# A change to a kernel

A Trainium2 kernel in raw Bass. Each change is traced through the code before it is run; then its result is given, and at the end why.

## The inputs

From the reference program:

~~~python
D_MODEL = 1024
BATCH = 1
SEQ = 1024
DEPTH = 1
DEC_BATCH = 1
DEC_SEQ = 512
PAST_LEN = 128
D_MIX = D_MODEL
HEAD_DIM = 64
CONV_W = 3 * D_MIX // 8
FOURIER_W = D_MIX // 4
SGU_W = D_MIX - CONV_W - FOURIER_W
CONV_HEADS = CONV_W // HEAD_DIM
FOURIER_GROUPS = FOURIER_W // HEAD_DIM
SGU_HEADS = SGU_W // HEAD_DIM
CONV_K = 3
CHUNK = 128
IN_W = 3 * CONV_W + FOURIER_W + 2 * SGU_W
SPLITS = (CONV_W, 2 * CONV_W, 3 * CONV_W, 3 * CONV_W + FOURIER_W, 3 * CONV_W + FOURIER_W + SGU_W)
N_EXPERTS = 16
CAPACITY_FACTOR = 2
D_EXPERT = D_MODEL
N_MOD = 6
EPS = 1e-6
kernel_name = 'hybrid_parallel_conv_fourier_sgu_ec_moe_encoder'
_drawn_inputs = setup_inputs
def setup_inputs(seed: int = 0) -> dict:
    key = jax.random.key(seed)
    ks = jax.random.split(key, 24)
    nrm = jax.random.normal
    f32 = jnp.float32
    return {
        'x_prompt': nrm(ks[0], (BATCH, SEQ, D_MODEL), f32),
        'x_sample': nrm(ks[1], (DEC_BATCH, DEC_SEQ, D_MODEL), f32),
        'c_prompt': nrm(ks[2], (BATCH, D_MODEL), f32),
        'c_sample': nrm(ks[3], (DEC_BATCH, D_MODEL), f32),
        'w_ada': nrm(ks[4], (DEPTH, D_MODEL, N_MOD * D_MODEL), f32) * (0.5 * D_MODEL ** -0.5),
        'b_ada': nrm(ks[5], (DEPTH, N_MOD * D_MODEL), f32) * 0.02,
        'g_mix': 1.0 + 0.02 * nrm(ks[6], (DEPTH, D_MODEL), f32),
        'w_in': nrm(ks[7], (DEPTH, D_MODEL, IN_W), f32) * D_MODEL ** -0.5,
        'conv_w': nrm(ks[8], (DEPTH, CONV_K, CONV_W), f32) * CONV_K ** -0.5,
        'g_sgu': 1.0 + 0.02 * nrm(ks[9], (DEPTH, SGU_W), f32),
        'w_spatial': nrm(ks[10], (DEPTH, SGU_HEADS, CHUNK, CHUNK), f32) * CHUNK ** -0.5,
        'b_spatial': 1.0 + 0.02 * nrm(ks[11], (DEPTH, SGU_HEADS, CHUNK), f32),
        'g_grp': 1.0 + 0.02 * nrm(ks[12], (DEPTH, D_MIX), f32),
        'w_out': nrm(ks[13], (DEPTH, D_MIX, D_MODEL), f32) * D_MIX ** -0.5,
        'g_ffn': 1.0 + 0.02 * nrm(ks[14], (DEPTH, D_MODEL), f32),
        'w_router': nrm(ks[15], (DEPTH, D_MODEL, N_EXPERTS), f32) * D_MODEL ** -0.5,
        'w_gate': nrm(ks[16], (DEPTH, N_EXPERTS, D_MODEL, D_EXPERT), f32) * D_MODEL ** -0.5,
        'w_up': nrm(ks[17], (DEPTH, N_EXPERTS, D_MODEL, D_EXPERT), f32) * D_MODEL ** -0.5,
        'w_down': nrm(ks[18], (DEPTH, N_EXPERTS, D_EXPERT, D_MODEL), f32) * D_EXPERT ** -0.5,
        'g_final': 1.0 + 0.02 * nrm(ks[19], (D_MODEL,), f32),
    }
def setup_inputs(seed=0):
    import zlib
    import numpy as np
    out = dict(_drawn_inputs(seed))
    spreads = {}
    factors = {'g_mix': 5.952,
     'g_sgu': 8.0,
     'b_spatial': 8.0,
     'g_grp': 8.0,
     'g_ffn': 8.0,
     'g_final': 2.829}
    for name, (base, spread) in spreads.items():
        noise = np.random.default_rng([zlib.crc32(name.encode()), seed]).standard_normal(out[name].shape)
        drawn = base * np.exp(spread * noise) if base else spread * noise
        out[name] = __import__('jax').numpy.asarray(drawn.astype(out[name].dtype))
    for name, factor in factors.items():
        out[name] = (out[name] * factor).astype(out[name].dtype)
    return out
~~~

## The kernel

This version passes the check below. Parts that the changes do not touch are left out, as marked.

~~~python
import numpy as np
import concourse.bass as bass
from concourse import mybir
P = 128
D = 1024
KB = D // P
W = (1024, 512)
BASE = (0, W[0])
TOK = sum(W)
NT = TOK // P
GT = 4
GW = GT * P
NG = tuple(w // GW for w in W)
TL = tuple(w // P for w in W)
T0 = (0, TL[0])
CONV_W, FOUR_W, SGU_W = 384, 256, 384
HD = 64
# ... lines 18 to 21 left out
NE = 16
CAP_P, CAP_S = 2 * W[0] // NE, 2 * W[1] // NE
CAP = CAP_P + CAP_S
CAPS = (CAP_P, CAP_S)
# ... lines 26 to 31 left out
SPL = 6
FB = D // P
N_EARLY = 2
FIN_GROUPS = ((0, 2), (2, 5), (5, 8), (8, 12))
F32, F32R, U32 = mybir.dt.float32, mybir.dt.float32r, mybir.dt.uint32
ACT = mybir.ActivationFunctionType
ALU = mybir.AluOpType
# ... lines 39 to 45 stand in the diff
    out, blocks, ada = [], 0, 0
    for i in range(3):
        out += [("zc", i), ("za", i), ("zb", i)]
    out += [("zv", 0), ("zv", 1), ("vt", 0), ("zv", 2), ("vt", 1), ("zf", 0), ("vt", 2), ("zf", 1), ("zu", 0),
            ("ab", 0), ("zu", 1), ("zu", 2)]
    if s:
        return out
    mixed = []
    for step in out:
        mixed.append(step)
        if step[0] in COL:
            blocks += 1
            for _ in range(0 if blocks < 3 else 2 if blocks < 17 else 4):
                mixed.append(("ada", ada))
                ada += 1
    assert ada == N_ADA * KB
    return mixed
FIRST = (("zc", 0), ("za", 0))
def weight_stream():
    out = []
    for s in range(2):
        for kind, i in z_steps(s):
# ... lines 68 to 77 left out
def bank_events():
# ... lines 79 to 86 left out
    def x_blocks(s, g, first, end):
        for b in range(first, end):
            job("hT", s, g, b)
    def router_blocks(s, t):
        for half in range(2):
# ... lines 92 to 112 left out
    for s in range(2):
        for n, (kind, i) in enumerate(z_steps(s)):
# ... lines 115 to 136 left out
            if s and n == AFF_STEP:
                for g in range(NG[0]):
                    job("aff", 0, g)
# ... lines 140 to 142 left out
        for name in ("even", "odd"):
            for fb in range(2):
                opened(name, s, fb)
            for fb in range(2):
                filled(name, s, fb)
        for t in range(TL[s]):
            if t >= 2:
# ... lines 150 to 156 stand in the diff
                    opened("out", s, t, k, h)
                for h in range(2):
                    filled("out", s, t, k, h)
            if t == 0:
                job("ssq", s)
            if t >= 2:
                job("lg", s, t - 2)
# ... lines 164 to 177 left out
    for g in range(NG[1]):
        job("aff", 1, g)
# ... lines 180 to 197 left out
    home, before, user, now_open, left = {}, {}, {}, set(), {b: -1 for b in range(8)}
# ... lines 199 to 215 left out
        half = s // 2
# ... lines 217 to 228 left out
def encoder_kernel(nc, a, y_p, y_s):
    K = 1024
    base = (nc.sbuf_base + 63) // 64 * 64
    def at(name, offset, shape, dt=F32):
        return nc.alloc_sbuf_tensor_at(name, [P] + shape, dt, offset=base + int(offset))
    def pair(name, offsets, shape, dt=F32):
        return [at(f"{name}{s}", offsets[s] * K, shape(W[s]), dt) for s in range(2)]
    hT = pair("hT", (0, 32), lambda w: [2, KB, w], F32R)
    Yhl = pair("Yhl", (0, 32), lambda w: [w // GW, KB, 2, GW], F32R)
# ... lines 238 to 244 left out
    xg = pair("xg", (128, 0), lambda w: [w // GW, GT, D])
    ht_a = [[at(f"ht_a{s}{n}", o * K, [GW]) for n, o in enumerate(offs)] for s, offs in enumerate(((160, 162), (176, 178)))]
    ht_d = [[at(f"ht_d{s}{n}", o * K, [GW]) for n, o in enumerate(offs)] for s, offs in enumerate(((164, 166), (196, 162)))]
# ... lines 248 to 252 left out
    vF = pair("vF", (150, 92), lambda w: [2, GW])
# ... lines 254 to 256 left out
    AB = pair("AB", (168, 168), lambda w: [w // P, 2, 2, P])
    SQ = [pair(f"SQ{k}_", o, lambda w: [w]) for k, o in enumerate(((160, 164), (176, 172), (168, 168)))]
    sqt = [pair(f"sqt{k}_", o, lambda w: [w]) for k, o in enumerate(((164, 166), (180, 174), (172, 170)))]
    wraw = at("wraw", 184 * K, [RS, D])
    svt = at("svt", 196 * K, [GW])
# ... lines 262 to 267 left out
    xr = at("xr", 64 * K, [2, D])
    x2 = at("x2", 72 * K, [2, D])
    h2 = at("h2", 80 * K, [GT, D])
    L = [at("L0", 160 * K, [TL[0], NE]), at("L1", 162 * K, [TL[1], NE])]
    idxu = at("idxu", 160.5 * K, [P], U32)
    lgT = at("lgT", 161 * K, [P])
    vals = at("vals", 161.5 * K, [P])
# ... lines 275 to 281 stand in the diff
    xT = at("xT", 40 * K, [KB, 2 * CAP], F32R)
    hid = at("hid", 52 * K, [FB, 2 * CAP], F32R)
    whi = at("whi", 64 * K, [SPL, KB * CW], F32R)
    wlo = at("wlo", 112 * K, [SPL, KB * CW], F32R)
    gu_l = at("gu_l", 160 * K, [2, 2, CAP])
    gu = at("gu", 163 * K, [2, 2, CAP])
    sg = at("sg", 166 * K, [2, CAP])
# ... lines 289 to 293 left out
    fin = [at(f"fin{t}", o * K, [D]) for t, o in enumerate((32, 36, 0, 4, 8, 12, 16, 20, 24, 28, 64, 68))]
# ... lines 295 to 347 left out
    home, before = bank_plan(events)
# ... lines 349 to 352 left out
    for who in ("act", "dve", "dve_sums", "dve_mod"):
        nth |= {k: n + 1 for n, k in enumerate(k for k in drains if drainer[k] == who)}
# ... lines 355 to 361 left out
    def bank(*key):
        return ps[:, home[key], :]
# ... lines 364 to 417 left out
    sel_ready, wrt_in, exp_in, exp_out, aff_ready, topk_ready, routed = sems(
# ... lines 419 to 449 left out
    with nc.Block() as block:
        @block.sync
        def _(sp):
# ... lines 453 to 568 left out
        def _(pool):
# ... lines 570 to 600 left out
            def scatter(e, copies):
# ... lines 602 to 606 left out
                pool.indirect_dma_start(acc_d, bass.IndirectOffsetOnAxis(ap=iscat[:, 0:1], axis=0), ye[:, 0, :],
                                        None, compute_op=ALU.add).then_inc(scattered, 16)
                pool.indirect_dma_start(acc_d, bass.IndirectOffsetOnAxis(ap=iscat[0:CAP_S, 1:2], axis=0),
                                        ye[0:CAP_S, 1, :], None, compute_op=ALU.add).then_inc(scattered, 16)
# ... lines 611 to 639 left out
            pool.indirect_dma_start(accg[0:CAP_S, 1, :], None, acc_d,
                                    bass.IndirectOffsetOnAxis(ap=iscat[0:CAP_S, 1:2], axis=0)).then_inc(accg_in, 16)
# ... lines 642 to 646 left out
            pool.indirect_dma_start(y_s[0], bass.IndirectOffsetOnAxis(ap=rowy[0:CAP_S, 0:1], axis=0),
                                    ye[0:CAP_S, 1, :], None).then_inc(rows_out, 16)
        @block.scalar
        def _(act):
            n_step, n_split = [0], [0]
            def step(ins):
                ins.then_inc(act_step, 1)
                n_step[0] += 1
            def after_step():
                act.wait_ge(act_step, n_step[0])
            def drain(ins, *key):
                assert drainer[key] == "act"
                ins.then_inc(drained["act"], 1)
# ... lines 660 to 672 left out
            def split_ahead(chunks):
                last = ring_n[chunks[-1]] + SR - 1
                end = len(ring) if ring_n[chunks[0]] >= first_s else first_s
# ... lines 676 to 701 left out
            def hT_drains(s, g, pairs):
                act.wait_ge(gsm_ready, 2 if pairs.stop <= 2 else 4)
                cols = slice(GW * g, GW * (g + 1))
                for i in pairs:
# ... lines 706 to 713 left out
                    drain(act.activation(hT[s][:, 0, 2 * i, cols], tmp, ACT.Copy), "hT", s, g, 2 * i)
                    act.wait_ge(ht_mod, n + 1)
                    act.activation(hT[s][:, 0, 2 * i + 1, cols], ht_d[s][n % 2][:, :], ACT.Copy).then_inc(hT_hi, 1)
            def mixers(s):
# ... lines 718 to 721 left out
                for n, (kind, i) in enumerate(z_steps(s)):
# ... lines 723 to 729 left out
                    for g in range(NG[s]):
                        cols = slice(GW * g, GW * (g + 1))
                        if kind == "zc":
# ... lines 733 to 735 left out
                            drain(act.activation(zc_sb[s][:, cols], bank("zc", s, i, g), ACT.Copy), "zc", s, i, g)
                        if kind == "zf":
                            wait_filled(act, "zf", s, i, g)
                            drain(act.activation(zfT[s][:, i, cols], bank("zf", s, i, g), ACT.Copy), "zf", s, i, g)
                        if kind == "zu":
# ... lines 741 to 744 left out
                            drain(act.activation(Y[s][:, 5 + i, cols], bank("zu", s, i, g), ACT.Gelu_apprx_tanh),
                                  "zu", s, i, g)
                        if kind == "zv":
# ... lines 748 to 751 left out
                            drain(act.activation(vF[s][:, m % 2, :], bank("zv", s, i, g), ACT.Gelu_apprx_tanh),
# ... lines 753 to 755 left out
                    if kind == "ab":
# ... lines 757 to 759 left out
                        for t in range(1, TL[s], 2):
                            wait_filled(act, "ab", s, t)
                            drain(act.activation(AB[s][:, t, :, :, :].rearrange("p a b c -> p (a b c)"),
# ... lines 763 to 773 left out
            def mixers_end(s):
# ... lines 775 to 792 left out
                for fb in range(2):
                    wait_filled(act, "even", s, fb)
                    drain(act.activation(Y[s][:, 3 + fb, half:2 * half], bank("even", s, fb)[:, 0:half], ACT.Copy),
# ... lines 796 to 806 left out
            def h2T_drain(s, t):
                wait_filled(act, "h2T", s, t, 0)
                wait_h2t_free(act, s, t)
                drain(act.activation(h2T[:, 0:GT, :].rearrange("p b n -> p (b n)"), bank("h2T", s, t, 0), ACT.Copy),
                      "h2T", s, t, 0)
            def lg_drain(s, t):
                wait_filled(act, "lg", s, t)
                wait_lgt_free(act, s, t)
                drain(act.activation(lgT[:, :], bank("lg", s, t)[:, 0:P], ACT.Copy), "lg", s, t)
            def residual(s):
                for t in range(TL[s]):
# ... lines 818 to 820 left out
                    for h in range(2):
# ... lines 822 to 824 left out
                        drain(act.activation(x2[:, tt % 2, GW * h:GW * (h + 1)], bank("out", s, t, 0, h), ACT.Copy,
# ... lines 826 to 890 left out
            def final_rsqrt(n):
                first, end = FIN_GROUPS[n]
                act.wait_ge(var_f, n + 1)
                act.activation(rsf[:, first:end], rsf[:, first:end], ACT.Sqrt).then_inc(std_f, 1)
# ... lines 895 to 942 left out
        def _(pe):
# ... lines 944 to 950 left out
            def fill(ins, *key):
                assert events[order[0]] == ("fill", key), (key, events[order[0]])
                order[0] += 1
                ins.then_inc(bank_filled, 1)
            def mm(out, lhsT, rhs, start, stop):
                return pe.matmul(out, lhsT, rhs, start=start, stop=stop, skip_group_check=True)
            def ada_mix(half):
                open_bank("adam", half)
                for k in range(KB):
                    pe.wait_ge(ada_in[KB * half + k], 16)
                    for j in range(4):
                        ins = mm(ada_bank("adam", half)[32 * j:32 * (j + 1), :], silw[:, k, :],
# ... lines 963 to 971 left out
            def ada(c):
# ... lines 973 to 977 left out
                for j in range(4):
                    ins = mm(ada_bank("ada", n)[32 * j:32 * (j + 1), :], silw[:, k, :],
# ... lines 980 to 982 left out
                    if k < KB - 1:
                        ins.then_inc(ada_used, 1)
# ... lines 985 to 997 left out
            def z_first(s, g, i):
# ... lines 999 to 1002 left out
                for k in (2 * i, 2 * i + 1):
                    for kind, b in FIRST:
# ... lines 1005 to 1007 left out
                        for w, h in ((0, 0), (0, 1), (1, 0)):
                            ins = mm(bank(kind, s, b, g), slot_of(c)[:, w, P * k:P * (k + 1)],
# ... lines 1010 to 1012 left out
            def w_in_block(s, kind, i):
# ... lines 1014 to 1016 left out
                for k in range(KB):
                    cols = slice(P * k, P * (k + 1))
                    for w, h in ((0, 0), (0, 1), (1, 0)):
                        for g in range(NG[s]):
                            last = k == KB - 1 and w == 1
                            ins = mm(out[g], slot_of(c)[:, w, cols], hT[s][:, h, k, GW * g:GW * (g + 1)],
# ... lines 1023 to 1025 left out
            def mixers(s):
                for i in range(KB // 2):
                    wait_pair(s, NG[s] - 1, i)
                for n, (kind, i) in enumerate(z_steps(s)):
# ... lines 1030 to 1042 left out
                    else:
                        wait_drained(pe, "zf", s, 1, NG[s] - 1)
                        for t in range(TL[s]):
                            half = TL[s] // 2
                            first = 2 * P * (t % half) + t // half
                            out = open_bank("ab", s, t)
                            for fb in range(2):
                                ins = pe.matmul(out[:, 2 * P * fb:2 * P * (fb + 1)],
# ... lines 1051 to 1061 left out
            def gating(s):
                pe.wait_ge(v_ready, T0[s] + TL[s])
                wait_drained(pe, "wsp", 1)
                for i in range(3):
                    for g in range(NG[s]):
                        out = open_bank("sv", s, i, g)
                        for t in range(GT):
                            for q in range(2):
                                h = 2 * i + q
                                ins = pe.matmul(out[HD * q:HD * (q + 1), P * t:P * (t + 1)],
# ... lines 1072 to 1074 left out
            def sequence_dft(s):
# ... lines 1076 to 1078 left out
                for par, name in enumerate(("even", "odd")):
                    out = [open_bank(name, s, fb) for fb in range(2)]
                    for m in range(tiles * par, tiles * (par + 1)):
# ... lines 1082 to 1084 left out
                        for fb in range(2):
                            for ab in range(2):
                                ins = mm(out[fb][:, 0:half], AB[s][:, m, fb, ab, :],
# ... lines 1088 to 1091 left out
                        if not last:
                            ins.then_inc(dft_used, 1)
            def w_out_tile(s, t):
                tile = slice(P * (t % GT), P * (t % GT + 1))
                for k in NORMS:
# ... lines 1097 to 1102 left out
                    for b in blocks:
                        for y, w in ((0, 0), (0, 1), (1, 0)):
                            for h in range(2):
                                last = b == blocks[-1] and y == 1
                                ins = mm(out[h], Yhl[s][:, t // GT, b, y, tile], wo[:, b, w, GW * h:GW * (h + 1)],
# ... lines 1108 to 1118 left out
            def router_logits(s, t):
                out = open_bank("lg", s, t)
                pe.wait_ge(wrt_in, 16)
                for half in range(2):
                    wait_drained(pe, "h2T", s, t, half)
                    for j in range(GT):
                        ins = mm(out[32 * j:32 * (j + 1), 0:P], silw[:, GT * half + j, :], h2T[:, GT * half + j, :],
# ... lines 1126 to 1139 left out
            def index_columns(s):
                pe.wait_ge(topk_ready, s + 1)
                out = open_bank("idx", s)
                cap = CAPS[s]
                pe.transpose(out[0:cap, 0:NE], vals[0:NE, 0:cap], ident[0:NE, 0:NE])
                fill(pe.transpose(out[:, NE:2 * NE], idxf[0:NE, 0:P], ident[0:NE, 0:NE]), "idx", s)
# ... lines 1146 to 1150 left out
            for n, heads in enumerate((range(4), range(4, N_SGU))):
                out = open_bank("wsp", n)
                for i, h in enumerate(heads):
# ... lines 1154 to 1174 left out
            z_first(0, 1, 3)
            for s in range(2):
                mixers(s)
                gating(s)
                sequence_dft(s)
                for t in range(TL[s]):
                    if t >= 2:
# ... lines 1182 to 1188 stand in the diff
                        pe.wait_ge(sq_added, 5 * (s + 1))
                        pe.wait_ge(ones_set, 1)
                        out = open_bank("ssq", s)
                        for n in range(3 * TL[s]):
                            ins = pe.matmul(out[:, n:n + 1], SQ[n % 3][s][:, P * (n // 3):P * (n // 3 + 1)], ones[:, :],
                                            start=True, stop=True)
                        fill(ins, "ssq", s)
# ... lines 1196 to 1212 left out
            def tokens(e):
                pe.wait_ge(xe_in, e * 32 + 32)
                for k in range(4):
                    for i in range(2):
                        cols = slice(P * (k + 4 * i), P * (k + 4 * i + 1))
                        pe.transpose(ps[:, k, CAP * i:CAP * i + CAP_P], xe[:, 0, cols], ident[:, :])
                    both = ps[:, k, 0:2 * CAP].rearrange("p (a n) -> p a n", a=2)[:, :, CAP_P:CAP]
                    pe.transpose(both, xe[:, 1, P * k:P * (k + 1)], ident[:, :]).then_inc(t_filled, 1)
            def product(out, slot, f):
                for k in range(KB):
                    w = slice(CW * k + P * (f % 2), CW * k + P * (f % 2) + P)
# ... lines 1224 to 1277 left out
        def _(dve):
            n_step, n_split = [0], [0]
            def step(ins):
                ins.then_inc(dve_step, 1)
                n_step[0] += 1
            def after_step():
                dve.wait_ge(dve_step, n_step[0])
            def drain(ins, *key):
                ins.then_inc(drained[drainer[key]], 1)
            def split_lo(c):
                dve.wait_ge(ws_hi, split_n[c] + 1)
                pair_of = wo[:, c[1], :, :] if c[0] == "wo" else slot_of(c)
                dve.tensor_tensor(pair_of[:, 1, :], wraw[:, raw_n[c] % RS, :], pair_of[:, 0, :].bitcast(F32),
                                  ALU.subtract).then_inc(ws_lo, 1)
            def split_ahead(chunks):
                last = ring_n[chunks[-1]] + SR - 1
                end = len(ring) if ring_n[chunks[0]] >= first_s else first_s
# ... lines 1295 to 1299 left out
            for j in (2, 3):
                after_step()
                ins = dve.tensor_tensor(sel[:, :], sel[:, :], ident[:, 32 * j:32 * j + NE], ALU.add)
                step(ins) if j < 3 else ins.then_inc(sel_ready, 1)
            wait_filled(dve, "vec")
            drain(dve.tensor_copy(VT[:, :], bank("vec")[:, 0:V_N]), "vec")
            def ada_drain(n):
# ... lines 1307 to 1310 left out
                drain(dve.tensor_tensor(cols, ada_bank("ada", n), brow_r[:, n, :], ALU.add), "ada", n)
            def x_norm(s, g):
# ... lines 1313 to 1315 left out
                dve.tensor_scalar(r, ssx[:, tt:tt + GT], 1.0 / D, EPS, ALU.mult, ALU.add).then_inc(var_x, 1)
# ... lines 1317 to 1319 left out
                for t in range(GT):
                    x = xg[s][:, g, t, :]
                    dve.tensor_scalar(x, x, rsx[:, tt + t:tt + t + 1], None, ALU.mult).then_inc(xn_ready, 1)
            def hT_drains(s, g, pairs):
                cols = slice(GW * g, GW * (g + 1))
                for i in pairs:
# ... lines 1326 to 1328 left out
                    dve.tensor_scalar(tmp, bank("hT", s, g, b), scale_of(s, b), shift_of(s, b),
                                      ALU.mult, ALU.add).then_inc(ht_mod, 1)
                    wait_drained(dve, "hT", s, g, b - 1)
                    dve.tensor_tensor(hT[s][:, 1, b - 1, cols], ht_a[s][n % 2][:, :],
                                      hT[s][:, 0, b - 1, cols].bitcast(F32), ALU.subtract).then_inc(hT_lo, 1)
                    dve.wait_ge(hT_hi, n + 1)
                    drain(dve.tensor_tensor(hT[s][:, 1, b, cols], tmp, hT[s][:, 0, b, cols].bitcast(F32),
# ... lines 1336 to 1344 left out
            def ab_and_v(s):
# ... lines 1346 to 1353 left out
                dve.tensor_scalar(r, r, 1.0 / SGU_W, EPS, ALU.mult, ALU.add).then_inc(var_v, 1)
                for t in range(0, TL[s], 2):
                    wait_filled(dve, "ab", s, t)
                    drain(dve.tensor_copy(AB[s][:, t, :, :, :].rearrange("p a b c -> p (a b c)"), bank("ab", s, t)),
# ... lines 1358 to 1361 left out
                for t in range(TL[s]):
                    dve.tensor_scalar(v[s][:, t, :], v[s][:, t, :], r[:, t:t + 1], None, ALU.mult).then_inc(v_ready, 1)
            def mixers(s, between):
# ... lines 1365 to 1371 left out
                for n, (kind, i) in enumerate(z_steps(s)):
# ... lines 1373 to 1377 left out
                    for g in range(NG[s]):
                        cols = slice(GW * g, GW * (g + 1))
                        if kind == "za":
                            wait_filled(dve, "za", s, i, g)
                            wait_drained(dve, "zc", s, i, g)
                            drain(dve.tensor_tensor(a_pad[s][:, 1 + GW * g:1 + GW * (g + 1)], bank("za", s, i, g),
                                                    zc_sb[s][:, cols], ALU.mult), "za", s, i, g)
                        if kind == "zb":
                            wait_filled(dve, "zb", s, i, g)
                            drain(dve.tensor_tensor(Y[s][:, i, cols], bank("zb", s, i, g), cv[s][:, cols], ALU.mult),
                                  "zb", s, i, g)
                        if kind == "vt":
                            wait_filled(dve, "vt", s, i, g)
                            drain(dve.tensor_copy(v[s][:, GT * g:GT * (g + 1), P * i:P * (i + 1)],
# ... lines 1392 to 1401 left out
            def gating(s):
                dve.wait_ge(bsp_in, 16 * N_SGU)
                wait_drained(dve, "ada", N_ADA - 1)
                for i in range(3):
                    for g in range(NG[s]):
                        cols = slice(GW * g, GW * (g + 1))
# ... lines 1408 to 1410 left out
                        step(dve.scalar_tensor_tensor(
                            out=svt[:, :].rearrange("p (a n) -> p a n", a=GT),
                            in0=bank("sv", s, i, g).rearrange("p (a n) -> p a n", a=GT),
                            scalar=VT[:, V_GSGU + i:V_GSGU + i + 1],
                            in1=bsp[:, i:i + 1, :].to_broadcast([P, GT, P]), op0=ALU.mult, op1=ALU.add))
                        after_step()
                        wait_drained(dve, "zu", s, i, g)
                        drain(dve.tensor_tensor(Y[s][:, 5 + i, cols], Y[s][:, 5 + i, cols], svt[:, :], ALU.mult),
                              "sv", s, i, g)
            n_y = [0]
            def y_split_lo(s, blocks):
                for b in blocks:
                    n_y[0] += 1
                    dve.wait_ge(y_hi, n_y[0])
                    dve.scalar_tensor_tensor(out=Yhl[s][:, :, b, 1, :],
                                             in0=Y[s][:, b, :].rearrange("p (g n) -> p g n", n=GW),
                                             scalar=VT[:, V_GGRP + b:V_GGRP + b + 1],
                                             in1=Yhl[s][:, :, b, 0, :].bitcast(F32), op0=ALU.mult, op1=ALU.subtract
                                             ).then_inc(y_lo, 1)
            def mixers_end(s):
                half = W[s] // 2
# ... lines 1432 to 1434 left out
                def add_square(n):
# ... lines 1436 to 1439 left out
                    dve.tensor_tensor(SQ[k][s][:, :], SQ[k][s][:, :], sqt[k][s][:, :], ALU.add).then_inc(sq_added, 1)
                w_out_lo(0)
                gating(s)
                w_out_lo(1)
                y_split_lo(s, range(3))
                w_out_lo(2)
                y_split_lo(s, range(5, KB))
                w_out_lo(3, 4)
# ... lines 1448 to 1453 stand in the diff
                    wait_filled(dve, "odd", s, fb)
                    wait_drained(dve, "even", s, fb)
                    o, e = bank("odd", s, fb)[:, 0:half], Y[s][:, 3 + fb, half:2 * half]
                    step(dve.tensor_tensor(Y[s][:, 3 + fb, 0:half], o, e, ALU.add))
                    after_step()
                    drain(dve.tensor_tensor(e, e, o, ALU.subtract), "odd", s, fb)
# ... lines 1460 to 1462 left out
                tiles = slice(T0[s], T0[s] + TL[s])
                drain(dve.tensor_copy(ssy[:, tiles, :].rearrange("p t k -> p (t k)"), bank("ssq", s)[:, 0:3 * TL[s]]),
                      "ssq", s)
                wait_drained(dve, "ssq", s)
                for k, width in enumerate((CONV_W, FOUR_W, SGU_W)):
                    dve.tensor_scalar(rsy[:, tiles, k:k + 1], ssy[:, tiles, k:k + 1], 1.0 / width, EPS, ALU.mult,
                                      ALU.add).then_inc(var_y, 1)
# ... lines 1470 to 1472 left out
            def h2T_drain(s, t):
                wait_filled(dve, "h2T", s, t, 1)
                wait_h2t_free(dve, s, t)
                drain(dve.tensor_copy(h2T[:, GT:KB, :].rearrange("p b n -> p (b n)"), bank("h2T", s, t, 1)),
                      "h2T", s, t, 1)
            def lt_drain(s, t):
                wait_filled(dve, "lt", s, t)
                drain(dve.tensor_copy(L[s][:, t, :], bank("lt", s, t)[:, 0:NE]), "lt", s, t)
            def residual(s):
                dve.wait_ge(ffn_in, 48 * (s + 1))
                dve.scalar_tensor_tensor(out=gsf_b[:, :], in0=gsf_b[:, :], scalar=1.0, in1=gffn_b[:, :],
                                         op0=ALU.add, op1=ALU.mult).then_inc(gsf_ready, 1)
                dve.wait_ge(gsf_ready, s + 1)
                dve.wait_ge(gtm_in, 16 * (s + 1))
                for t in range(TL[s]):
                    tt = T0[s] + t
                    if t >= 2:
# ... lines 1490 to 1496 stand in the diff
                            o = x2[:, tt % 2, GW * h:GW * (h + 1)]
                            wait_filled(dve, "out", s, t, k, h)
                            wait_drained(dve, "out", s, t, before, h)
                            drain(dve.scalar_tensor_tensor(out=o, in0=bank("out", s, t, k, h),
                                                           scalar=rsy[:, tt, k:k + 1], in1=o, op0=ALU.mult,
                                                           op1=ALU.add), "out", s, t, k, h)
# ... lines 1503 to 1508 left out
                    step(dve.tensor_tensor(o, o, gtm_b[:, :], ALU.mult))
                    dve.wait_ge(xr_in[tt % 2], 16 * (tt // 2 + 1))
                    after_step()
                    dve.tensor_tensor(o, o, xr[:, tt % 2, :], ALU.add).then_inc(x2_ready, 1)
# ... lines 1513 to 1517 left out
                    dve.tensor_scalar(r, ss2[:, tt:tt + 1], 1.0 / D, EPS, ALU.mult, ALU.add).then_inc(var_2, 1)
                    dve.wait_ge(std_2, tt + 1)
                    step(dve.reciprocal(r, r))
                    after_step()
                    hh = h2[:, tt % GT, :]
                    step(dve.scalar_tensor_tensor(out=hh, in0=x2[:, tt % 2, :], scalar=r, in1=gsf_b[:, :],
                                                  op0=ALU.mult, op1=ALU.mult))
                    after_step()
                    dve.tensor_tensor(hh, hh, shf_b[:, :], ALU.add).then_inc(h2_ready, 1)
                    if s == 0 and t == GT + 1:
                        x_norm(1, 0)
                    if s == 0 and t == GT + 2:
# ... lines 1530 to 1539 stand in the diff
                    lt_drain(1, TL[1] - 1)
            def softmax(s):
                n = TL[s]
                wait_drained(dve, "lt", s, n - 1)
                step(dve.tensor_reduce(smax[:, 0:n, 0], L[s][:, 0:n, :], AX.X, ALU.max))
                after_step()
                dve.tensor_tensor(L2[:, 0:n, :], L[s][:, 0:n, :], smax[:, 0:n, :].to_broadcast([P, n, NE]), ALU.subtract
                                  ).then_inc(exp_in, 1)
                dve.wait_ge(exp_out, s + 1)
                step(dve.tensor_reduce(smax[:, 0:n, 0], L2[:, 0:n, :], AX.X, ALU.add))
                after_step()
                step(dve.reciprocal(smax[:, 0:n, :], smax[:, 0:n, :]))
                after_step()
# ... lines 1553 to 1575 stand in the diff
                if s:
                    step(dve.memset(halfrow[0:CAP_S, :], float(2 * BASE[s])))
                    step(dve.memset(halfrow[CAP_S:P, :], float(2 * BASE[s] + 1)))
                    step(dve.memset(gates[cap:P, s, :], 0.0))
                    step(dve.memset(rowid[cap:P, s, :], 0))
                    after_step()
                dve.tensor_copy(gates[0:cap, s, :], bank("idx", s)[0:cap, 0:NE]).then_inc(routed, 1)
                dve.tensor_scalar(rowid[0:cap, s, :], bank("idx", s)[0:cap, NE:2 * NE], float(BASE[s]), None, ALU.add
                                  ).then_inc(routed, 1)
                if s:
                    dve.tensor_scalar(rowg[:, 1, :], bank("idx", 1)[:, NE:2 * NE], 2.0, halfrow[:, 0:1], ALU.mult, ALU.add
                                      ).then_inc(routed, 1)
                else:
                    dve.tensor_copy(rowg[:, 0, :], bank("idx", 0)[:, NE:2 * NE]).then_inc(routed, 1)
                if s:
                    dve.tensor_copy(rowy[0:cap, :], bank("idx", 1)[0:cap, 2 * NE - 1:2 * NE]).then_inc(routed, 1)
                dve.wait_ge(routed, 7 if s else 3)
                drain(dve.memset(tick[:, 0:1], 0.0), "idx", s)
                wait_drained(dve, "idx", s)
            def mod_drain(half):
                dve.wait_ge(brow_in, 16 * 6)
                wait_filled(dve, "adam", half)
                drain(dve.tensor_tensor(stage_m[:, half, :], ada_bank("adam", half), brow_m[:, half, :], ALU.add),
                      "adam", half)
                wait_filled(dve, "mod", half)
                drain(dve.tensor_copy(modT[:, half, :, :, :], ada_bank("mod", half).rearrange(
                    "p (m j n) -> p m j n", m=2, j=4)[:, :, :, 0:2]), "mod", half)
                wait_drained(dve, "mod", half)
                for s in range(2):
                    gmix = VT[:, V_GMIX + 4 * half:V_GMIX + 4 * half + 4].rearrange("p (c m) -> p m c", c=2)
                    dve.scalar_tensor_tensor(out=gsm[:, s, half, :, :], in0=modT[:, half, :, 2:4, s], scalar=1.0,
                                             in1=gmix, op0=ALU.add, op1=ALU.mult).then_inc(gsm_ready, 1)
# ... lines 1608 to 1610 left out
            for n, (h0, h1) in enumerate(((0, 4), (4, N_SGU))):
                wait_filled(dve, "wsp", n)
                drain(dve.tensor_copy(wspT[:, h0:h1, :].rearrange("p a n -> p (a n)"),
                                      bank("wsp", n)[:, 0:P * (h1 - h0)]), "wsp", n)
            for _ in FIRST:
# ... lines 1616 to 1627 left out
            def routing_of_prompt(n):
                if n in (1, 3, 5):
                    lt_drain(0, 5 + n // 2)
                if n in (1, 3):
                    h2T_drain(0, 6 + n // 2)
                if n == SOFTMAX_STEP:
                    softmax(0)
# ... lines 1635 to 1643 stand in the diff
            aff_drains(1)
            for n in range(CAP_S // 8):
                topk_eight(1, n)
            topk_end(1)
            chosen(1)
            def split(e, j):
                dve.wait_ge(w_hi, e * N_CH + (j + 1))
                dve.tensor_tensor(wlo[:, j % SPL, :], raw[:, j % RAW, :], whi[:, j % SPL, :].bitcast(F32), ALU.subtract
                                  ).then_inc(w_split, 1)
            def tokens_lo(e):
                for k in range(4):
                    dve.wait_ge(t_hi, e * 4 + (k + 1))
                    dve.tensor_tensor(xT[:, k:k + 5:4, CAP:2 * CAP],
                                      ps[:, k, 0:2 * CAP].rearrange("p (a n) -> p a n", a=2),
                                      xT[:, k:k + 5:4, 0:CAP].bitcast(F32), ALU.subtract).then_inc(t_lo, 1)
            def hidden_lo(e, f):
                dve.wait_ge(hid_hi, e * FB + (f + 1))
                for dst, src in ((CAP, slice(CAP_P, CAP)), (CAP + CAP_S, slice(0, CAP_P))):
                    n = src.stop - src.start
                    dve.tensor_tensor(hid[:, f, dst:dst + n], hidf[:, f % 2, src], hid[:, f, src].bitcast(F32), ALU.subtract
                                      ).then_inc(hid_lo, 1)
            def outputs(e):
# ... lines 1666 to 1670 left out
                for n in range(2):
                    cols = slice(GW * n, GW * (n + 1))
                    dve.scalar_tensor_tensor(out=ye[:, 0, cols], in0=ps[:, 4 + n, :], scalar=gcur[:, 0:1],
                                             in1=gtf_b[:, 0, cols], op0=ALU.mult, op1=ALU.mult).then_inc(ye_ready, 1)
                dve.wait_ge(ysl_copied, e + 1)
                y = ye[0:CAP_S, 1, :]
                dve.tensor_tensor(y.rearrange("p (a n) -> p a n", a=2), ps[0:CAP_S, 6:8, :],
                                  ysl[0:CAP_S, :].rearrange("p (a n) -> p a n", a=2), ALU.add).then_inc(ye_sum, 1)
                dve.wait_ge(ye_sum, e + 2)
                dve.scalar_tensor_tensor(out=y, in0=y, scalar=gcur[0:CAP_S, 1:2], in1=gtf_b[0:CAP_S, 1, :],
                                         op0=ALU.mult, op1=ALU.mult).then_inc(ye_ready, 1)
            def expert(e, last=False):
                for f in range(FB):
                    b = 2 * (f % 2)
                    dve.wait_ge(lo_copied, e * FB + (f + 1))
                    dve.tensor_tensor(gu[:, f % 2, :, :], ps[:, b:b + 2, 0:CAP], gu_l[:, f % 2, :, :], ALU.add).then_inc(gu_summed, 1)
# ... lines 1687 to 1690 left out
                    dve.tensor_tensor(hidf[:, f % 2, :], sg[:, f % 2, :], gu[:, f % 2, 1, :], ALU.mult).then_inc(hid_done, 1)
# ... lines 1692 to 1699 left out
            def final_var(n):
                first, end = FIN_GROUPS[n]
                dve.wait_ge(ssf_ready, end)
# ... lines 1703 to 1705 left out
                dve.reciprocal(rsf[:, first:end], rsf[:, first:end]).then_inc(rsf_ready, 1)
            def final_scale(t):
                n = [t < end for _, end in FIN_GROUPS].index(True)
                dve.wait_ge(rsf_ready, n + 1)
                dve.scalar_tensor_tensor(out=fin[t][:, :], in0=fin[t][:, :], scalar=rsf[:, t:t + 1], in1=gfin_b[:, :],
                                         op0=ALU.mult, op1=ALU.mult).then_inc(fin_ready, 1)
            def rows_final(n):
                y, r = ye[0:CAPS[n], n, :], ssr[0:CAPS[n], n:n + 1]
                dve.wait_ge(ssr_ready, n + 1)
                dve.tensor_scalar(r, r, 1.0 / D, EPS, ALU.mult, ALU.add).then_inc(var_r, 1)
# ... lines 1716 to 1720 left out
            def last_outputs():
# ... lines 1722 to 1731 left out
                for n in range(2):
                    cols = slice(GW * n, GW * (n + 1))
                    dve.scalar_tensor_tensor(out=ye[:, 0, cols], in0=ps[:, 4 + n, :], scalar=gcur[:, 0:1],
                                             in1=gtf_b[:, 0, cols], op0=ALU.mult, op1=ALU.mult).then_inc(ye_ready, 1)
                dve.wait_ge(ye_ready, e * 3 + 2)
                dve.wait_ge(accg_in, 32)
                dve.tensor_tensor(ye[:, 0, :], ye[:, 0, :], accg[:, 0, :], ALU.add).then_inc(rows_sum, 1)
                dve.wait_ge(ysl_copied, NE)
                y = ye[0:CAP_S, 1, :]
                dve.tensor_tensor(y.rearrange("p (a n) -> p a n", a=2), ps[0:CAP_S, 6:8, :],
                                  ysl[0:CAP_S, :].rearrange("p (a n) -> p a n", a=2), ALU.add).then_inc(ye_sum, 1)
                dve.wait_ge(ye_sum, NE + 1)
                dve.scalar_tensor_tensor(out=y, in0=y, scalar=gcur[0:CAP_S, 1:2], in1=gtf_b[0:CAP_S, 1, :],
                                         op0=ALU.mult, op1=ALU.mult).then_inc(ye_ready, 1)
                dve.wait_ge(ye_ready, e * 3 + 3)
                dve.tensor_tensor(y, y, accg[0:CAP_S, 1, :], ALU.add).then_inc(rows_sum, 1)
# ... lines 1748 to 1774 left out
~~~

## The check

Each version is built for the chip and then run in the instruction-level simulator with its race detector on. The run must end, and the outputs must be finite and agree with the reference within bounds. A version can fail by a data race, a semaphore race, a deadlock, NaN or inf, wrong values, a read of memory that it has not written, or a refusal by the build. The simulator fills memory that was never written with NaN and refuses most reads of bytes that still belong to an earlier tile.

## Change 1, to the kernel above

~~~diff
--- before.py
+++ after.py
@@ -39,7 +39,8 @@
 AX = mybir.AxisListType
 V_C, V_GMIX, V_GGRP, V_CONV, V_GSGU, V_N = 0, 16, 24, 32, 41, 44
 SOFTMAX_STEP, AFF_STEP = 5, 6
-ROUNDS_LATE = 2
+IDX_TILE = 1
+HALF_AT = 32
 NORMS = (0, 2, 1)
 BLOCKS = (range(0, 3), range(3, 5), range(5, 8))
 def z_steps(s):
@@ -150,7 +151,7 @@
                 router_blocks(s, t - 2)
             if t >= 3:
                 job("lt", s, t - 3)
-            if s and t == TL[1] - 1:
+            if s and t == IDX_TILE:
                 job("idx", 0)
             for k in NORMS:
                 for h in range(2):
@@ -275,7 +276,8 @@
     idxf = at("idxf", 162.5 * K, [P])
     L2 = at("L2", 163 * K, [TL[0], NE])
     affm = at("affm", 163.5 * K, [TL[0], NE])
-    aff = at("aff", 176 * K, [W[0]])
+    aff = at("aff", 176 * K, [W[0] // 2])
+    merge_v, merge_i, merge_m = (at(f"merge_{n}", (178 + i / 2) * K, [P]) for i, n in enumerate("vim"))
     wsp6 = at("wsp6", 172 * K, [N_SGU, P])
     raw = at("raw", 0, [RAW, KB * CW])
     xe = at("xe", 32 * K, [2, D])
@@ -1182,7 +1184,7 @@
                         router_blocks(s, t - 2)
                     if t >= 3:
                         router_tokens(s, t - 3)
-                    if s and t == TL[1] - 1:
+                    if s and t == IDX_TILE:
                         index_columns(0)
                     w_out_tile(s, t)
                     if t == 0:
@@ -1448,6 +1450,8 @@
                 add_square(0)
                 add_square(1)
                 w_out_lo(5, 6, 7)
+                if s:
+                    topk_end(0)
                 add_square(2)
                 add_square(3)
                 for fb in range(2):
@@ -1490,7 +1494,7 @@
                         h2T_drain(s, t - 2)
                     if t >= 3:
                         lt_drain(s, t - 3)
-                    if s and t == TL[1] - 1:
+                    if s and t == IDX_TILE:
                         chosen(0)
                     for k, before in ((2, 0), (1, 2)):
                         for h in range(2):
@@ -1530,10 +1534,6 @@
                         for _ in range(2):
                             split_lo(ring[n_split[0]])
                             n_split[0] += 1
-                    if s and t < ROUNDS_LATE:
-                        topk_eight(0, CAP_P // 8 - ROUNDS_LATE + t)
-                    if s and t == ROUNDS_LATE:
-                        topk_end(0)
                 if s:
                     lt_drain(1, TL[1] - 2)
                     h2T_drain(1, TL[1] - 1)
@@ -1553,23 +1553,49 @@
                 dve.tensor_tensor(affm[:, 0:n, :], L2[:, 0:n, :], smax[:, 0:n, :].to_broadcast([P, n, NE]), ALU.mult
                                   ).then_inc(aff_ready, 1)
             def aff_drains(s):
+                half = W[s] // 2
+                if s == 0:
+                    step(dve.memset(aff[0:HALF_AT, :], 0.0))
+                    after_step()
                 for g in range(NG[s]):
                     wait_filled(dve, "aff", s, g)
-                    drain(dve.tensor_copy(aff[0:NE, GW * g:GW * (g + 1)], bank("aff", s, g)[0:NE, :]), "aff", s, g)
+                    for q in range(2):
+                        first, end = max(GW * g, half * q), min(GW * (g + 1), half * (q + 1))
+                        if first < end:
+                            ins = dve.tensor_copy(aff[HALF_AT * q:HALF_AT * q + NE, first - half * q:end - half * q],
+                                                  bank("aff", s, g)[0:NE, first - GW * g:end - GW * g])
+                            if end < GW * (g + 1):
+                                step(ins)
+                    drain(ins, "aff", s, g)
                 wait_drained(dve, "aff", s, NG[s] - 1)
             def topk_eight(s, n):
-                eight, row = slice(8 * n, 8 * n + 8), aff[0:NE, 0:W[s]]
+                eight, row = slice(8 * n, 8 * n + 8), aff[0:HALF_AT + NE, 0:W[s] // 2]
                 after_step()
-                step(dve.max(vals[0:NE, eight], row))
+                step(dve.max(vals[0:HALF_AT + NE, eight], row))
                 after_step()
-                step(dve.max_index(idxu[0:NE, eight], vals[0:NE, eight], row))
-                step(dve.match_replace(row, vals[0:NE, eight], row, -2.0))
+                step(dve.max_index(idxu[0:HALF_AT + NE, eight], vals[0:HALF_AT + NE, eight], row))
+                step(dve.match_replace(row, vals[0:HALF_AT + NE, eight], row, -2.0))
             def topk_end(s):
+                cap = CAPS[s]
+                first, second = slice(0, NE), slice(HALF_AT, HALF_AT + NE)
+                v0, i0, other, where = vals[first, 0:cap], idxf[first, 0:cap], merge_v[first, 0:cap], merge_i[first, 0:cap]
                 after_step()
+                step(dve.tensor_copy(other, vals[second, 0:cap][:, ::-1]))
+                step(dve.tensor_scalar(where, idxu[second, 0:cap][:, ::-1], float(W[s] // 2), None, ALU.add))
+                step(dve.tensor_copy(i0, idxu[first, 0:cap]))
+                after_step()
+                step(dve.tensor_tensor(merge_m[first, 0:cap], v0, other, ALU.is_ge))
+                step(dve.tensor_tensor(i0, i0, where, ALU.subtract))
+                after_step()
+                step(dve.tensor_tensor(v0, v0, other, ALU.max))
+                step(dve.tensor_tensor(i0, i0, merge_m[first, 0:cap], ALU.mult))
+                after_step()
+                ins = dve.tensor_tensor(i0, i0, where, ALU.add)
                 if s:
-                    step(dve.tensor_copy(idxf[0:NE, CAP_S:2 * CAP_S], idxu[0:NE, 0:CAP_S]))
+                    step(ins)
                     after_step()
-                dve.tensor_copy(idxf[0:NE, 0:CAPS[s]], idxu[0:NE, 0:CAPS[s]]).then_inc(topk_ready, 1)
+                    ins = dve.tensor_copy(idxf[0:NE, CAP_S:2 * CAP_S], idxf[0:NE, 0:CAP_S])
+                ins.then_inc(topk_ready, 1)
             def chosen(s):
                 cap = CAPS[s]
                 wait_filled(dve, "idx", s)
@@ -1635,9 +1661,12 @@
                 if n == AFF_STEP:
                     aff_drains(0)
                 if AFF_STEP < n:
-                    topk_eight(0, n - AFF_STEP - 1)
-            assert len(z_steps(1)) == AFF_STEP + 1 + CAP_P // 8 - ROUNDS_LATE
+                    for _ in range(2 if n in (AFF_STEP + 1, AFF_STEP + 2) else 1):
+                        topk_eight(0, n_round[0])
+                        n_round[0] += 1
+            n_round = [0]
             mixers(1, routing_of_prompt)
+            assert n_round[0] == CAP_P // 8
             mixers_end(1)
             residual(1)
             softmax(1)
~~~

### Trace

1. Hunks in order.
 - Constants: `ROUNDS_LATE` goes; `IDX_TILE = 1` and `HALF_AT = 32` come.
 - `bank_events`: `job("idx", 0)` moves from t=3 to t=1.
 - SBUF: `aff` shrinks to 512 columns; `merge_v/i/m` are placed at 178, 178.5 and 179 K.
 - PE: `index_columns(0)` moves to t=1.
 - DVE `mixers_end`: `topk_end(0)` is added when s=1.
 - DVE `residual`: `chosen(0)` moves to t=1; the late rounds and the old `topk_end(0)` go.
 - `aff_drains`, `topk_eight`, `topk_end`: each row is split over partitions 0-15 and 32-47, then merged.
 - `routing_of_prompt`: two rounds at n=7 and n=8, with a counter and an assert.

2. Is any use of `ROUNDS_LATE` left? The printed uses were two event/assert expressions and the residual block; all are replaced. `n_round = [0]` runs before `mixers(1, routing_of_prompt)`, so the closure finds it.

3. Round count. `z_steps(1)` has 9 + 9 + 3 = 21 steps, n = 0..20. `AFF_STEP < n` holds for n=7..20, 14 steps, with two extra rounds: 16 = CAP_P // 8. The assert holds. The rounds use n_round 0,1 at n=7, 2,3 at n=8, 4 at n=9, and 15 at n=20. Slices run from 0:8 to 120:128 of `vals`, which has P=128 columns.

4. SBUF bytes. `aff` is 512*4 = 2048 bytes, 176-178 K. Each merge buffer is 512 bytes, so they end at 179.5 K, inside the old `aff` range of 176-180 K. Other printed owners there are `ht_a[1]` (176, 178), `SQ1_0` (176-180) and `AB0` (168-184). For s=1, `AB1` ends at 176, `SQ1_1` is 172-174 and `sqt1_1` is 174-176. No printed owner is live beside the new ones in pass 1.

5. Does the new memset run too early? `step(dve.memset(aff[0:HALF_AT, :], 0.0))` precedes `wait_filled(dve, "aff", s, g)`, so it lacks that wait. Old readers of the bytes: ACT reads `ht_a[1]` for its even drain, and DVE waits `wait_drained(dve, "hT", s, g, b - 1)` before its own read. Those reads belong to the hT work that feeds mixers(1). DVE's own reads of `ht_a[1]` increment `hT_lo`, and whether DVE waits on that lies in left-out lines, but all are far earlier on the same strict FIFO, with many waited steps between. PE's read of `SQ1_0` is covered by the ssq fill DVE waits for in mixers_end(0). Nothing printed stays open.

6. Is every byte of the 48-partition row written? s=0: the memset fills partitions 0-31, 512 columns; `after_step()` orders the copies behind it. g=0: q=0 gives 0..512, q=1 gives first=512,end=512, skipped; the copy goes to partitions 0-15. g=1: q=0 gives 512..512, skipped; q=1 gives 512..1024, destination columns 0:512 on partitions 32-47, bank columns 0:512. Partitions 16-31 hold zeros. The row is full.
 s=1: half=256, g=0. q=0 copies 0:256 and is stepped because 256 < 512. q=1 copies bank 256:512 to partitions 32-47, columns 0:256, and drains. Partitions 16-31 hold zeros or -2.0 from the first pass, finite.

7. Can the bank be rewritten while the stepped q=0 copy still reads? The drain sits on q=1 only. The next PE job after `aff` 1 in the printed order is `idx` 1, behind `pe.wait_ge(topk_ready, s + 1)`. `topk_ready` follows `after_step()` calls that wait `dve_step`, which includes q=0. Ordered.

8. Operands. Copying from partition 0 to partition 32 is one input and one output, each at a quadrant start; the Trainium skill, in the VectorE page, only makes an instruction held when start quadrants change. The hang clause needs two SBUF tensor inputs in different quadrants. The merge operands `v0`, `other`, `i0`, `where`, `merge_m` all start at partition 0, and the partition-32 reads are by single-input instructions. So the clause never applies. `[:, ::-1]` is a step of -1 inside the row, which the same page admits as an ordinary step; how the builder spells such a slice is not shown.

9. `topk_eight`: max writes `vals[0:48]`, `after_step`, then max_index and match_replace both read vals; match_replace rewrites `row` while max_index reads it on the same queue without a wait. That pair is the same instruction order as before. Dead zero rows: 128 zeros out of 512 are taken in pass 0; in pass 1, 64 more out of at least 128 left in 256 columns. Finite throughout.

10. Is the merge the true top set? Two descending lists a, b of length 128: max(a_i, b_(127-i)) for all i yields exactly the 128 largest. Each half has 512 (or 256) tokens against 128 (or 64), so no -2.0 enters. Index: i0 = (i - where)*m + where; m=1 gives i, m=0 gives where = local + 512 (or 256). Values are small integers, exact in fp32. The order is not sorted, but `vals` and `idxf` carry the same permutation, so gate and row stay paired; each token is still unique.

11. Ordering inside `topk_end`. The first group waits for the last round. `merge_m` and `i0 - where` run after a wait; `max` overwrites `v0` only after another `after_step`, so merge_m's read is over. The final add follows a wait that covers `max`, hence `topk_ready` implies vals. In s=1 the add is stepped and waited before the copy to 64:128. PE's transposes read `vals[0:NE, 0:cap]` and `idxf[0:NE, 0:P]`, 128 columns written in both passes.

12. Deadlock at t=1? DVE increments `topk_ready` in mixers_end(1), before `add_square(2)`, needing only `dve_step`. PE reaches t=1 after ssq 1, which needs `sq_added` 10; that comes later in the same DVE function without needing idx. PE fills idx before `w_out_tile(1, 1)`; its bank's earlier user is from t=0 or older, drained before DVE reaches `chosen(0)` at t=1. No cycle.

13. Do event and drain orders agree? Events: idx before the opens of tile 1. PE: `index_columns(0)` before `w_out_tile`. DVE: `chosen(0)` before the (2,0),(1,2) drains. All three use `IDX_TILE`, so fill order and drain counts match. The bank plan's body is left out.

14. Does earlier `routed` release a gather too soon? `xe` at 32 K overlies `Yhl1` (32-64 K), read by PE in tiles 1-3. The old position also came before tile 3's reads, so `routed` alone was never sufficient protection; the Pool waits are left out. The counts stay 3 and 3+4=7. `vals` is rewritten by topk_eight(1) only after `wait_filled(dve, "idx", s)` in chosen(0), which covers PE's reads.

15. Weighing: no fault is found. The riskiest new access is the write of `merge_v/i/m` at 178 K and the early memset at 176 K; printed tensors close these through the hT drain wait and the ssq fill. The remaining doubt is in unseen allocations near 178 K late in pass 1, and the reversed slice. The forecast is a pass.

Verdict before the run: it passes the check (chance of passing: 80 in 100).

### Result

The version passed the check. It also gave the right result on a Trainium2 chip.

## Why change 1 passed

A near version read memory that it had not written, or went out of bounds:

~~~text
RuntimeError: Attempt to read data for sbuf tensor aff_122 (id: 79) accessed memory that's potentially conflicting with
  - ht_a10_66 (line 234, 
~~~

From that version to this one:

~~~diff
--- before.py
+++ after.py
@@ -1555,4 +1555,7 @@
             def aff_drains(s):
                 half = W[s] // 2
+                if s == 0:
+                    step(dve.memset(aff[0:HALF_AT, :], 0.0))
+                    after_step()
                 for g in range(NG[s]):
                     wait_filled(dve, "aff", s, g)
~~~

`topk_eight` now hands `dve.max`, `dve.max_index` and `dve.match_replace` one window, `aff[0:HALF_AT + NE, 0:W[s] // 2]`, which is partitions 0 to 47. The copies in `aff_drains` write only `HALF_AT * q` to `HALF_AT * q + NE`, that is 0-15 and 32-47. Partitions 16-31 lie in the window and hold no token.

The line that keeps this right is `step(dve.memset(aff[0:HALF_AT, :], 0.0))`. It writes partitions 0-31 over all 512 columns, and `after_step()` puts it before the copies that overwrite 0-15.

The near version lacks exactly these three lines. Its message says that a read of `aff` met memory still belonging to `ht_a10`. `ht_a[1][0]` is placed at 176 K, the address of `aff`. The reader is likely the first `dve.max`. The rule comes from the task's statement of the simulator and from the message: most reads of bytes of an earlier tensor are refused before the new one writes them.

The memset runs only for `s == 0`. The second pass still reads 16-31, in columns 0 to 255, but those bytes by then hold zeros or the -2.0 left by `match_replace`.

Rows 16-31 of `vals` and `idxu` reach no result, because `topk_end` takes only `slice(0, NE)` and `slice(HALF_AT, HALF_AT + NE)`.

The trace in hindsight. Step 6 decided it: it asked whether all 48 partitions are written and closed that with the memset. Step 15 ranked the merge writes and the early timing of the memset as riskiest, not the read of partitions 16-31, where the near run failed.

Step 2 is false: "two event/assert expressions and the residual block". No printed event expression used `ROUNDS_LATE`; the uses were one assert and three in the residual block.

Step 12's "earlier user is from t=0 or older" rested on the left-out bank plan, and step 14's `xe` question on left-out Pool waits. The pass settles, for the simulator, the reversed slice, the early memset, the merge buffers near 178 K and the deadlock question. The chip run gave the right result too, though one run does not prove every order.

To carry over. When separate row groups are placed at partitions 0 and 32 and one instruction then spans both, check that something writes the partitions between them before the first read, and that no other tensor takes those bytes before a later pass reads them again.
